# A change to a kernel

A Trainium2 kernel in raw Bass. Each change is traced through the code before it is run; then its result is given, and at the end why.

## The inputs

From the reference program:

~~~python
D_MODEL = 2048
BATCH = 1
SEQ = 256
DEPTH = 1
MIX_WIDTH = D_MODEL
RWKV_WIDTH = MIX_WIDTH // 2
CONV_WIDTH = MIX_WIDTH - RWKV_WIDTH
HEAD_DIM = 64
RWKV_HEADS = RWKV_WIDTH // HEAD_DIM
CONV_GROUPS = CONV_WIDTH // HEAD_DIM
CONV_K = 3
DECAY_LORA = max(32, int(round(1.8 * RWKV_WIDTH ** 0.5 / 32)) * 32)
AAA_LORA = max(32, int(round(1.8 * RWKV_WIDTH ** 0.5 / 32)) * 32)
GATE_LORA = max(32, int(round(0.6 * RWKV_WIDTH ** 0.8 / 32)) * 32)
RWKV_COLS = 3 * RWKV_WIDTH + DECAY_LORA + AAA_LORA + GATE_LORA
CONV_COLS = 3 * CONV_WIDTH
IN_COLS = RWKV_COLS + CONV_COLS
NORM_EPS = 1e-6
GN_EPS = 64e-5
PEER_HEADS = 8
N_KEYS = 128
N_EXPERTS = N_KEYS * N_KEYS
PEER_QUERY_DIM = 256
PEER_HALF = PEER_QUERY_DIM // 2
PEER_TOPK = 16
PEER_TOKEN_BLOCK = 128
kernel_name = 'hybrid_rwkv7_shortconv_peer_layer'
_drawn_inputs = setup_inputs
def setup_inputs(seed: int = 0) -> dict:
    key = jax.random.key(seed)
    ks = jax.random.split(key, 32)
    L, D = DEPTH, D_MODEL
    nrm = lambda k, shape, std: jax.random.normal(k, shape, jnp.float32) * std
    return {
        'x': nrm(ks[0], (BATCH, SEQ, D), 1.0),
        'c': nrm(ks[1], (BATCH, D), 1.0),
        'ada_w': nrm(ks[2], (L, D, 6 * D), 0.5 * D ** -0.5),
        'ada_b': nrm(ks[3], (L, 6 * D), 0.01),
        'pre_mix_w': 1.0 + nrm(ks[4], (L, D), 0.02),
        'post_mix_w': 1.0 + nrm(ks[5], (L, D), 0.02),
        'w_in': nrm(ks[6], (L, D, IN_COLS), D ** -0.5),
        'rwkv_mix': jax.random.uniform(ks[7], (L, RWKV_COLS), jnp.float32),
        'w0': -1.0 + nrm(ks[8], (L, RWKV_WIDTH), 0.5),
        'w_up': nrm(ks[9], (L, DECAY_LORA, RWKV_WIDTH), 0.1),
        'a0': nrm(ks[10], (L, RWKV_WIDTH), 0.1),
        'a_up': nrm(ks[11], (L, AAA_LORA, RWKV_WIDTH), 0.5 * AAA_LORA ** -0.5),
        'g_up': nrm(ks[12], (L, GATE_LORA, RWKV_WIDTH), GATE_LORA ** -0.5),
        'k_k': 0.85 + nrm(ks[13], (L, RWKV_WIDTH), 0.05),
        'k_a': 1.0 + nrm(ks[14], (L, RWKV_WIDTH), 0.05),
        'r_k': nrm(ks[15], (L, RWKV_HEADS, HEAD_DIM), 0.1),
        'ln_x_w': 1.0 + nrm(ks[16], (L, RWKV_WIDTH), 0.02),
        'ln_x_b': nrm(ks[17], (L, RWKV_WIDTH), 0.01),
        'conv_w': nrm(ks[18], (L, CONV_K, CONV_WIDTH), CONV_K ** -0.5),
        'conv_norm_w': 1.0 + nrm(ks[19], (L, CONV_WIDTH), 0.02),
        'w_out': nrm(ks[20], (L, MIX_WIDTH, D), MIX_WIDTH ** -0.5),
        'pre_ffn_w': 1.0 + nrm(ks[21], (L, D), 0.02),
        'post_ffn_w': 1.0 + nrm(ks[22], (L, D), 0.02),
        'w_q': nrm(ks[23], (L, D, PEER_HEADS * PEER_QUERY_DIM), D ** -0.5),
        'sub_keys_1': nrm(ks[24], (L, PEER_HEADS, N_KEYS, PEER_HALF), PEER_HALF ** -0.5),
        'sub_keys_2': nrm(ks[25], (L, PEER_HEADS, N_KEYS, PEER_HALF), PEER_HALF ** -0.5),
        'expert_u': nrm(ks[26], (L, N_EXPERTS, D), D ** -0.5),
        'expert_v': nrm(ks[27], (L, N_EXPERTS, D), (PEER_HEADS * PEER_TOPK) ** -0.5),
    }
def setup_inputs(seed=0):
    import zlib
    import numpy as np
    out = dict(_drawn_inputs(seed))
    spreads = {}
    factors = {'k_k': 2.943, 'ln_x_w': 3.373, 'ln_x_b': 5.758, 'post_ffn_w': 8.0}
    for name, (base, spread) in spreads.items():
        noise = np.random.default_rng([zlib.crc32(name.encode()), seed]).standard_normal(out[name].shape)
        drawn = base * np.exp(spread * noise) if base else spread * noise
        out[name] = __import__('jax').numpy.asarray(drawn.astype(out[name].dtype))
    for name, factor in factors.items():
        out[name] = (out[name] * factor).astype(out[name].dtype)
    return out
~~~

## The kernel

This version passes the check below. Parts that the changes do not touch are left out, as marked.

~~~python
from contextlib import ExitStack
import math
import numpy as np
import concourse.bass as bass
from concourse import mybir
ALU = mybir.AluOpType
ACT = mybir.ActivationFunctionType
AX = mybir.AxisListType
F32 = mybir.dt.float32
I32 = mybir.dt.int32
U32 = mybir.dt.uint32
BF16 = mybir.dt.bfloat16
P = 128
D = 2048
T = 256
TB = T // P
KC = D // P
VECS = 6
VEC_ORDER = (1, 0, 2, 3, 4, 5)
SL = 2048
RING = 8
GROUP = 512
KT = 4
TILES = KC // KT
ZS = T + 1
R, K, V, B, C, X_ = range(6)
WSLOTS = 6
LORA = 3
PAIRS = 8
PC = 16
MIX_R, MIX_K, MIX_V, W0, A0, K_K, K_A, R_K, LN_W, LN_B, CW0, CW1, CW2, CN = range(14)
CH = 64
NCH = T // CH
LEVELS = 6
DECAY = math.exp(-0.5)
HEADS, TOPK, NKEYS = 8, 16, 128
KTOP = HEADS * TOPK
ADA_SLOTS = 6
EG = 4
EW = D // EG
EK = KC // EG
EPOS = 8
A_BASE = 6
C_PMW, C_PFW, C_PG1, C_PG2, C_AB, C_C, C_ML, C_PP = 0, 16, 32, 48, 64, 160, 176, 180
NCOL = C_PP + PAIRS * PC
ACT_K = [k for k in range(KC) if k // 2 % 2 == 0]
VEC_K = [k for k in range(KC) if k // 2 % 2 == 1]
ACT_H = " ".join(f"h{k}" for k in ACT_K)
VEC_H = " ".join(f"h{k}" for k in VEC_K)
OUT_K = tuple(k for k in range(KC) if k % PAIRS != PAIRS - 1) + (PAIRS - 1, KC - 1)
OUT_BANKS = ((6, 7), (0, 1), (2, 3), (0, 1))
class Steps:
    def __init__(self, sem, names, lead=False):
        self.sem, self.names, self.per = sem, names.split(), len(names.split())
        assert len(set(self.names)) == self.per
        self.lead = self.per if lead else 0
        self.next = 0
    def at(self, name, i=0):
        return i * self.per + (self.lead + self.names.index(name) + 1)
    def done(self, ins, name):
        assert self.names[self.next % self.per] == name, (self.names[self.next % self.per], name)
        self.next += 1
        return ins.then_inc(self.sem, 1)
def build_layer(nc, x, cols, ada, w_in, w_tail, lora_up, keys,
                u_dense, u_rows, v_dense, v_rows, out):
    with ExitStack() as ctx:
        arena_size = 53200
        arena = ctx.enter_context(nc.sbuf_tensor("arena", [P, arena_size], F32))
        ps = ctx.enter_context(nc.psum_tensor("ps", [P, 4096], F32))
        top = [0]
        def take(n):
            a = top[0]
            top[0] += n
            assert top[0] <= arena_size, top[0]
            return a
        def view(a, *shape):
            n = int(np.prod(shape))
            v = arena[:, a:a + n]
            if len(shape) == 2:
                v = v.rearrange("p (a b) -> p a b", a=shape[0])
            if len(shape) == 3:
                v = v.rearrange("p (a b c) -> p a b c", a=shape[0], b=shape[1])
            return v
        def new(*shape):
            return view(take(int(np.prod(shape))), *shape)
        def sem(name):
            return ctx.enter_context(nc.semaphore(name))
        def bank(b, lo=0, hi=512):
            return ps[:, b * 512 + lo:b * 512 + hi]
        def pairs(b):
            return ps[:, b * 512:(b + 2) * 512].rearrange("p (a b) -> p a b", a=2)[:, :, 0:2 * (P + CH)].rearrange("p a (b c) -> p a b c", b=2)
        def bank3(b, n):
            return bank(b).rearrange("p (a b) -> p a b", a=n)
# ... lines 94 to 115 left out
        tz, sgz = new(T), new(2, T)
        kv = view(z_at, KC, P)
        acc_at = take(0)
        acc = new(D)
# ... lines 120 to 142 left out
        LT = new(NCH, P)
        LTm = [new(NCH, P) for _ in range(2)]
        X, XT, T1 = new(NCH, P), new(NCH, P), new(NCH, P)
        AKT = new(NCH, P)
        RBK = new(NCH, 2, CH)
        vtok, btok, ktok = new(NCH, P), new(NCH, P), new(NCH, P)
        UA = new(NCH, 2, P)
        QPb = new(NCH, 2, P)
        ET, Fw, St = new(2, P), new(3, P), new(2, P)
        top[0] = g_at
        xs = new(TB, D)
        mixrow = new(TB, D)
        gw1 = new(D)
        junk_at = take(0)
        junk = new(D)
        q_at = arena_size - 2 * TB * D
        assert take(0) <= q_at
        qT = view(q_at, KC, T)
        scores = [view(arena_size - (1 - b) * NKEYS * P - D, KC, NKEYS) for b in range(TB)]
        i32 = lambda v: v.bitcast(I32)
        u32 = lambda v: v.bitcast(U32)
        dense_at = arena_size - NKEYS * T
        half_at = [dense_at, dense_at + NKEYS * P]
        dense = view(dense_at, TB, NKEYS, P)
        top[0] = ring_at
        tile_at = [take(KU * P), take(KU * P)]
        top[0] = max(top[0], ring_at + SL)
        v16, i16 = new(2 * 2, TOPK), new(2 * 2, TOPK)
        iu = new(2 * 2, TOPK)
        repl_at = take(0)
        repl = new(D // 4)
        cand = new(2, TOPK * TOPK)
        hot = [view(repl_at, 4, P), view(repl_at + 4 * P, 4, P)]
        eq = new(2 * TOPK, TOPK)
        topv, pos, hi_u, lo_u, hi_f, lo_f = (new(2, TOPK) for _ in range(6))
        iota, minus_p = new(P), new(1)
        iota16 = iota[:, 0:TOPK]
        gsum, grec = new(HEADS), new(HEADS)
        idx = new(TB, KTOP)
# ... lines 182 to 186 left out
        row_at = take(0)
        u_row = [new(GU) for _ in range(UROWS)]
        tile_at += [take(KU * P), take(KU * P)]
        assert take(0) <= dense_at, (take(0), dense_at)
        u_tile = [view(a, KU, P) for a in tile_at]
        gate, idx1f, idx2f = (view(front_at + n * TB * KTOP, TB, KTOP) for n in range(3))
        val1T, wT = (view(front_at + (3 + n) * TB * KTOP, T) for n in range(2))
        q_slot = [ring[:, 7, :], view(yT_at, D), view(yT_at + D, D), gw1]
        total = [view(b * GU, GU) for b in range(TB)]
        v_row = [view(TB * GU, GU)] + [u_row[(n + TB * KTOP - UROWS) % UROWS] for n in range(UROWS)]
        spare = ring_at + 2 * KU * P
        assert spare + 2 * P <= ring_at + SL
        pick_w = [[eq[:, 8 * i:8 * (i + 1), :].rearrange("p a b -> p (a b)") for i in range(4)],
                  [view((TB + 1) * GU + i * P, P) for i in range(4)],
                  [idx1f[:, 0, :], view((TB + 1) * GU + 4 * P, P), view(spare, P), view(spare + P, P)]]
        assert (TB + 1) * GU + 5 * P <= KC * T
        gw2, xf = view(half_at[0], D), view(half_at[0] + D, TB, D)
        ff = [view(half_at[0] + (TB + 1) * D, D), view(half_at[1], D)]
        squares = view(half_at[1] + D, D)
        land = [sem(f"slot_landed{s}") for s in range(RING)]
        early_land = [sem(f"early_landed{s}") for s in range(ADA_SLOTS - 2)]
# ... lines 208 to 253 left out
        tile_ps, tile_out = sem("u_tile_product"), sem("u_tile_evacuated")
# ... lines 255 to 258 left out
        turned, turn_out = sem("one_hot_turned"), sem("turned_one_hot_evacuated")
        wT_ps, wT_out = sem("weights_turned"), sem("turned_weights_evacuated")
        vec_w = sem("weighted_one_hot")
        token_ps, token_out = sem("token_weights_ready"), sem("token_weights_evacuated")
        v_land = [sem(f"v_row_landed{s}") for s in range(len(v_row))]
        v_sum = sem("v_row_summed")
# ... lines 265 to 269 left out
        NADA = (VECS - 2) * KC
        def early_tile(q):
            n = q % ADA_SLOTS
            return (ring[:, WSLOTS + n, :], land[WSLOTS + n]) if n < 2 else (early[:, n - 2, :], early_land[n - 2])
        def early_free(eng, q):
            g, pos = divmod(q, EPOS)
            if pos == 0:
                eng.wait_ge(p0.sem, p0.at(f"w{g}"))
            eng.wait_ge(v0.sem, v0.at(f"d{g}_{pos}_1_1"))
        def sums(b):
            return ps[:, b * 5 * GROUP:b * 5 * GROUP + KU * P]
        def tile_of(a, n):
            return a[n] if isinstance(n, int) else a[bass.ds(n, 1)].rearrange("a p n -> p (a n)")
        @block.sync
        def _(sp):
# ... lines 285 to 332 left out
            def query_tile(q):
                sp.dma_start(q_slot[q % len(q_slot)], w_tail[22 + q]).then_inc(q_land[q % len(q_slot)], 16)
            def product_tile(j):
                sp.dma_start(u_tile[j % len(u_tile)].rearrange("p a b -> p (a b)"), u_dense[j]).then_inc(tile_land[j % len(u_tile)], 16)
            sp.wait_ge(w_used, WOUT + 16)
            sp.wait_ge(ada_used, NADA)
# ... lines 339 to 349 left out
            for j in range(4, NKEYS):
                sp.wait_ge(tile_ps, j - 3)
                product_tile(j)
            for j in range(NKEYS, 2 * NKEYS):
                sp.wait_ge(tile_ps, j - 3)
                sp.dma_start(u_tile[j % len(u_tile)].rearrange("p a b -> p (a b)"), v_dense[j - NKEYS]).then_inc(tile_land[j % len(u_tile)], 16)
                if j - 4 == NKEYS + (TB + 1) * D // P:
                    sp.wait_ge(stored, 16)
# ... lines 358 to 364 left out
        def _(pool):
            nconst = [0]
            def const(ins):
                nconst[0] += 1
                ins.then_inc(consts, 1)
            def after():
                pool.wait_ge(consts, nconst[0])
# ... lines 372 to 418 left out
            def next_a(j):
                for n, (name, d) in enumerate((("dr", dr), ("dk", dk), ("dv", dv))):
                    pool.wait_ge(z_out, j * 6 + (LORA + n + 1))
                    gn.done(tt(d, z[:, n, 0:T], z[:, n, 1:ZS], ALU.subtract), name)
                pool.wait_ge(vn.sem, vn.at("kkr", j))
                gn.done(tt(kk2, kkr, kkr, ALU.mult), "kk2")
            def next_b(j):
                pool.wait_ge(an.sem, an.at("Wi", j))
                pool.wait_ge(vn.sem, vn.at("kf", j))
                for h in range(2):
                    r = slice(h * 64, h * 64 + 64)
                    pool.wait_ge(gn.sem, gn.at(("kk2", "kb0")[h], j))
                    gn.done(tt(kb[r, :, r], kf[r, :].rearrange("p (c t) -> p c t", c=NCH),
                               Wi[r, :].rearrange("p (c t) -> p c t", c=NCH), ALU.mult), f"kb{h}")
                pool.wait_ge(gn.sem, gn.at("kb1", j))
                gn.done(tt(rt, zr.rearrange("p (c t) -> p c t", c=NCH), Wt.rearrange("p (c t) -> p c t", c=NCH), ALU.mult), "rt")
# ... lines 435 to 464 left out
            def gather(row, table, b, k, landed):
                nc.gpsimd.indirect_dma_start(
                    out=row, out_offset=None, in_=table[:, :],
                    in_offset=bass.IndirectOffsetOnAxis(ap=i32(idx[:, b, k:k + 1]), axis=0)).then_inc(landed, 16)
# ... lines 469 to 479 left out
            for n in range(TB * KTOP):
                b, k = divmod(n, KTOP)
                if n == 0:
                    pool.wait_ge(tile_ps, NKEYS)
                elif n < len(v_row):
                    pool.wait_ge(u_dot, TB * KTOP - UROWS + n)
                else:
                    pool.wait_ge(v_sum, n - len(v_row) + 1)
                gather(v_row[n % len(v_row)], v_rows, b, k, v_land[n % len(v_row)])
        def ring_junk(b):
            return yT.rearrange("p a b -> p (a b)")[:, b * D:(b + 1) * D]
        @block.scalar
        def _(act):
# ... lines 493 to 512 left out
            def z_copy(m, dst):
                act.wait_ge(w_used, m + 1)
                nc.scalar.activation(dst, bank(6 + z_bank[0] % 2, 0, T), ACT.Copy).then_inc(z_out, 1)
                z_bank[0] += 1
            def z_copy_first(m, dst):
                act.wait_ge(w_used, m + 1)
                nc.scalar.activation(dst, bank(m, 0, T), ACT.Copy).then_inc(z_out, 1)
            z_bank = [0]
            for n in range(LORA):
# ... lines 522 to 529 left out
            A = nc.scalar.activation
            flat = lambda v: v.rearrange("p a b -> p (a b)")
            def next_a(j, par):
                act.wait_ge(pn.sem, pn.at("wa", j))
                act.wait_ge(vn.sem, vn.at("npp", j))
                an.done(A(ewa[:, 0, :], bank(0, 0, T), ACT.Exp, bias=npp[:, W0:W0 + 1], scale=-1.0), "ew")
                an.done(A(ewa[:, 1, :], bank(0, T), ACT.Exp, bias=npp[:, A0:A0 + 1], scale=-1.0), "ea")
                act.wait_ge(pn.sem, pn.at("g", j))
                an.done(A(gT[par], bank(1, 0, T), ACT.Copy), "gT")
                act.wait_ge(vn.sem, vn.at("zv", j))
                for h in range(2):
                    r = slice(h * 64, h * 64 + 64)
                    an.done(A(vb[r, :, r], zv[r, :].rearrange("p (c t) -> p c t", c=NCH), ACT.Copy), f"vb{h}")
            def next_b(j):
                act.wait_ge(vn.sem, vn.at("cs", j))
                an.done(A(Wt, cs, ACT.Exp, scale=-DECAY), "Wt")
                an.done(A(Wi, cs, ACT.Exp, scale=DECAY), "Wi")
                act.wait_ge(vn.sem, vn.at("cse", j))
                an.done(A(We, cse, ACT.Exp, scale=-DECAY), "We")
                act.wait_ge(pn.sem, pn.at("kks", j))
                an.done(A(rn, bank(1, 0, T), ACT.Ln, bias=cst[:, 2:3]), "lnk")
                act.wait_ge(an.sem, an.at("lnk", j))
                an.done(A(rn, rn, ACT.Exp, scale=-0.5), "rn")
            def act_round(i, par, last):
                tiles = [0]
                def copies(point):
                    while not last and tiles[0] < TILES_AT[point]:
                        t = tiles[0]
                        if t == 3:
                            act.wait_ge(gm.sem, gm.at("cyb", i))
                        z_copy(i * 6 + (LORA + 6 + t), z[:, t, 1:ZS])
                        tiles[0] += 1
                def step(name, out, in_, func, **kw):
                    am.done(A(out, in_, func, **kw), name)
# ... lines 564 to 618 left out
            act.wait_ge(p2.sem, p2.at("gate1"))
            a2.done(nc.scalar.activation(gw1, ps[:, 1024:3072], ACT.Copy), "gw1")
            def mix_square(g, b):
                if g or b:
                    act.wait_ge(m_sq, 2 * g + b)
                nc.scalar.activation(junk[:, 0:GROUP], bank(OUT_BANKS[g][b]), ACT.Square, accum_out=ss[:, b * 4 + g:b * 4 + g + 1]).then_inc(m_sq, 1)
# ... lines 625 to 648 left out
                                             bias=modc[:, 3, k:k + 1], scale=s2c[:, k:k + 1]), f"h{k}")
            for g in range(4):
                act.wait_ge(w_used, WOUT + 16 + 4 * (g + 1))
                for h in range(2):
                    nc.scalar.activation(qT[:, 4 * g + 2 * h:4 * g + 2 * h + 2, :], bank3(2 * (g % 2) + h, 2), ACT.Copy).then_inc(q_out, 1)
                if g == 0:
                    act.wait_ge(p2.sem, p2.at("rows"))
                    a2.done(nc.scalar.activation(junk[:, 0:GU], ps[:, 2048:2048 + GU], ACT.Copy), "rows")
                if g == 0:
                    act.wait_ge(stored, 16)
                for b in range(TB):
                    act.wait_ge(sc_ps, 2 * g + b + 1)
                    nc.scalar.activation(scores[b][:, 4 * g:4 * g + 4, :], bank3(4 + 2 * (g % 2) + b, 4), ACT.Copy).then_inc(sc_out, 1)
            for j in range(NKEYS):
                act.wait_ge(tile_ps, j + 1)
                if j == (junk_at - half_at[1]) // P:
                    act.wait_ge(u_dot, EARLY)
                if j == NKEYS - D // P:
                    act.wait_ge(picked, 8)
                nc.scalar.activation(dense[:, :, j, :], bank(5 + j % 2, 0, T).rearrange("p (b t) -> p b t", b=TB), ACT.Copy).then_inc(tile_out, 1)
            act.wait_ge(idxT_ps, 1)
            nc.scalar.activation(idx2T, bank(7, 0, T), ACT.Copy).then_inc(idxT_out, 1)
            for c in range(2 * 4):
                b, g = divmod(c, 4)
                act.wait_ge(gates, c + 1)
                gv = gate[:, b, g * 2 * TOPK:(g + 1) * 2 * TOPK]
                nc.scalar.activation(gv, gv, ACT.Exp).then_inc(ar, 1)
            def one_hot(q):
                act.wait_ge(spread, q + 1)
                if q >= 2:
                    act.wait_ge(turned, q - 1)
                h = hot[q % 2].rearrange("p a b -> p (a b)")
                nc.scalar.activation(h, bank(0), ACT.Abs, bias=minus_p).then_inc(hot_out, 1)
                act.wait_ge(hot_out, 2 * q + 1)
                nc.scalar.activation(h, h, ACT.Relu, bias=ones[:, 0:1], scale=-1.0).then_inc(hot_out, 1)
            def by_token(q):
                b, t = divmod(4 * q, P)
                return dense[:, b, :, t:t + 4]
            def keep_turned(q):
                act.wait_ge(turned, q + 1)
                nc.scalar.activation(by_token(q), bank(7).rearrange("p (t k) -> p k t", t=4), ACT.Copy).then_inc(turn_out, 1)
            def keep_weights(q):
                act.wait_ge(token_ps, q + 1)
                nc.scalar.activation(by_token(q), bank(token_bank(q)).rearrange("p (t k) -> p k t", t=4), ACT.Copy).then_inc(token_out, 1)
            def gelu(b):
                act.wait_ge(act_done, b + 1)
                nc.scalar.activation(wv[:, b, :], actv[:, b, :], ACT.Gelu).then_inc(gelu_done, 1)
            def square(src, col, w):
                nc.scalar.activation(squares[:, 0:w], src, ACT.Square, accum_out=ss[:, col:col + 1]).then_inc(fin_a, 1)
            def norm(b, n):
                act.wait_ge(fin_a, n)
                nc.scalar.activation(ss[:, 14 + b:15 + b], ss[:, 8 + b:9 + b], ACT.Identity, bias=ss[:, 12 + b:13 + b]).then_inc(fin_a, 1)
                act.wait_ge(fin_a, 4 * (b + 1))
                nc.scalar.activation(lns[:, 12 + b:13 + b], ss[:, 14 + b:15 + b], ACT.Ln, bias=cst[:, 0:1], scale=1.0 / D).then_inc(fin_a, 1)
                act.wait_ge(fin_a, 4 * (b + 1) + 1)
                nc.scalar.activation(rstd[:, 12 + b:13 + b], lns[:, 12 + b:13 + b], ACT.Exp, scale=-0.5).then_inc(fin_a, 1)
            for q in range(T // 4):
                if q == P // 4 + 3:
                    gelu(0)
                one_hot(q)
                if q:
                    keep_turned(q - 1)
                if q > P // 4 + LAG:
                    keep_weights(q - P // 4 - LAG - 1)
            keep_turned(T // 4 - 1)
            for q in range(P // 4 - LAG - 1, P // 4):
                if q == P // 4 - LAG + 2:
                    gelu(1)
                keep_weights(q)
            nc.scalar.preload_act_table_set("natural_log_exp_and_others")
            for q in range(P // 4, T // 4):
                keep_weights(q)
            act.wait_ge(gw2_ps, 1)
            nc.scalar.activation(gw2[:, 0:3 * GROUP], ps[:, 2 * GROUP:5 * GROUP], ACT.Copy).then_inc(gw2_out, 1)
            nc.scalar.activation(gw2[:, 3 * GROUP:], bank(7), ACT.Copy).then_inc(gw2_out, 1)
            act.wait_ge(tile_ps, NKEYS + (D + GU) // P)
            act.wait_ge(v_sum, KTOP)
            square(total[0], 12, GU)
            act.wait_ge(fin_a, 1)
            act.wait_ge(tile_ps, 2 * NKEYS)
            square(sums(0), 8, KU * P)
            act.wait_ge(fin_a, 2)
            act.wait_ge(gated, 2)
            square(sums(1), 9, KU * P)
            norm(0, 2)
            act.wait_ge(v_sum, TB * KTOP)
            square(total[1], 13, GU)
            norm(1, 7)
        @block.tensor
        def _(pe):
            mm = nc.tensor.matmul
            def columns(v, out_bank, at):
                for k in range(KC):
                    last = mm(bank(out_bank, at + k, at + k + 1), v[:, k * P:(k + 1) * P], ones[:, 0:1], start=True, stop=True)
                return last
            pe.wait_ge(consts, NCONST)
            def direct(g):
# ... lines 746 to 757 left out
            def turn_sums(g):
                pe.wait_ge(v0.sem, v0.at(f"d{g}_{EPOS - 1}_1_1"))
                for v in range(2):
                    for c in range(EK):
                        last = mm(bank(6 + g % 2, v * EK + c, v * EK + c + 1), early_acc[:, g % 2, v, c * P:(c + 1) * P], ones[:, 0:1],
                                  start=False, stop=True, skip_group_check=True)
                p0.done(last, f"c{g}")
            def early_projection(k):
                pe.wait_ge(a0.sem, a0.at(f"h{k}"))
                for m in range(LORA + 3):
                    if k % (KC // 2) == 0:
                        pe.wait_ge(land[m], 16 * (k // (KC // 2) + 1))
                    mm(bank(m, 0, T), ring[:, m, k * P:(k + 1) * P], hT[:, k, :], start=(k == 0), stop=False)
# ... lines 771 to 792 left out
            def quarter(slot, b, q):
                eighth(slot, b, 2 * q)
                return eighth(slot, b, 2 * q + 1)
            def eighth(slot, b, e):
                w = ring[:, slot, :].rearrange("p (a b) -> p a b", a=KC)
                for k in range(2 * e, 2 * e + 2):
                    last = mm(bank(b, 0, T), w[:, k, :], hT[:, k, :], start=(k == 0), stop=(k == KC - 1))
                return last
            def first_quarter(n):
                m, q = LORA + 3 + n // 4, n % 4
                if q == 0:
                    pe.wait_ge(land[m % WSLOTS], 16 * (m // WSLOTS + 2))
                    if m >= WSLOTS + 2:
                        pe.wait_ge(z_out, m - 1)
                last = quarter(m % WSLOTS, 6 + m % 2, q)
                if q == 3:
                    last.then_inc(w_used, 1)
            pe.sem_inc(pn.sem, pn.lead)
            def next_a(j, first=False):
                pe.wait_ge(lw_in, j * 16 + 16)
                if first:
                    pe.wait_ge(a0.sem, a0.at("za"))
                mm(bank(0, 0, T), lw[:, 0, :], tz, start=True, stop=True)
                pn.done(mm(bank(0, T), lw[:, 1, :], tz, start=True, stop=True), "wa")
                if first:
                    first_quarter(0)
                    first_quarter(1)
                    pe.wait_ge(v0.sem, v0.at("sg"))
                mm(bank(1, 0, T), lw[:, 2, :], sgz[:, 0, :], start=True, stop=False)
                pn.done(mm(bank(1, 0, T), lw[:, 3, :], sgz[:, 1, :], start=False, stop=True), "g")
            def next_b(j):
                pe.wait_ge(gn.sem, gn.at("kk2", j))
                pe.wait_ge(an.sem, an.at("gT", j))
                pn.done(mm(bank(1, 0, T), bones, kk2, start=True, stop=True), "kks")
            def turn_half(h):
                for k in range(KC // 2):
                    last = nc.tensor.transpose(bank(2 + k // 4, k % 4 * P, k % 4 * P + P),
                                               acc[:, (h * KC // 2 + k) * P:(h * KC // 2 + k + 1) * P], ident)
                last.then_inc(mod_sum, 1)
            def out_block(g, n, b):
                m = WOUT + 4 * g + n // KT
                if n % KT == 0 and b == 0:
                    pe.wait_ge(land[m % WSLOTS], 16 * (m // WSLOTS + 2))
                w = ring[:, m % WSLOTS, n % KT * GROUP:(n % KT + 1) * GROUP]
                return mm(bank(OUT_BANKS[g][b]), yT[:, OUT_K[n], b * P:(b + 1) * P], w, start=(n == 0), stop=(n == KC - 1))
            def out_chunk(g, n):
                m = WOUT + 4 * g + n // KT
                for b in range(TB):
                    last = out_block(g, n, b)
                if n % KT == KT - 1:
                    last.then_inc(w_used, 1)
            def pe_round(i, par, last_round):
                S = pm
# ... lines 846 to 863 left out
                def blocks(b, l, r, name):
                    for c in range(NCH):
                        last = mm(bank(b, c * P, c * P + P), l[:, c, :], r[:, c, :], start=True, stop=True)
                    S.done(last, name)
                def turned(b, t, name):
                    for c in range(NCH):
                        last = nc.tensor.transpose(bank(b, c * P, c * P + P), t[:, c, :], ident)
                    S.done(last, name)
# ... lines 872 to 973 left out
            def groups(g, b0):
                for j in range(TILES):
# ... lines 976 to 979 left out
                    else:
                        pe.wait_ge(q_land[q % len(q_slot)], 16 * (q // len(q_slot) + 1))
                        w = q_slot[q % len(q_slot)].rearrange("p (a b) -> p a b", a=KT)
                    for kk in range(KT):
# ... lines 984 to 995 left out
            def rows(col, banks):
                for k in range(KC):
                    last = mm(bank(banks[k // 4], k % 4 * P, k % 4 * P + P), col[:, k:k + 1].broadcast_to([P, P]), ident, start=True, stop=True)
                return last
# ... lines 1000 to 1022 left out
            def turn_normed(b, k):
                return nc.tensor.transpose(bank(k // 2, k % 2 * T + b * P, k % 2 * T + b * P + P), mixrow[:, b, k * P:(k + 1) * P], ident)
            pe.wait_ge(v2.sem, v2.at("xn01"))
            pe.wait_ge(m_out, 8)
# ... lines 1027 to 1036 left out
            def score(g):
                pe.wait_ge(q_out, 2 * (g + 1))
                if g == 0:
                    pe.wait_ge(keys_in, 16)
                    pe.wait_ge(a2.sem, a2.at("rows"))
                for b in range(TB):
                    if g >= 2:
                        pe.wait_ge(sc_out, 2 * (g - 2) + b + 1)
                    for c in range(4 * g, 4 * g + 4):
                        last = mm(bank(4 + 2 * (g % 2) + b, (c % 4) * P, (c % 4) * P + P), qT[:, c, b * P:(b + 1) * P], kv[:, c, :], start=True, stop=True)
                    last.then_inc(sc_ps, 1)
            def h_rows(b, at):
                for k in range(KU, KC):
                    last = nc.tensor.transpose(ps[:, at + (k - KU) * P:at + (k - KU + 1) * P], h2T[:, k, b * P:(b + 1) * P], ident)
                return last
            for g in range(4):
                if g >= 2:
# ... lines 1054 to 1059 left out
            h_rows(0, 0)
            h_rows(1, GU).then_inc(h_ps, 1)
            pe.wait_ge(sc_out, 2 * 4)
            for j in range(NKEYS):
                pe.wait_ge(tile_land[j % len(u_tile)], 16 * (j // len(u_tile) + 1))
                if j >= 2:
                    pe.wait_ge(tile_out, j - 1)
                for k in range(KU):
                    last = mm(bank(5 + j % 2, 0, T), u_tile[j % len(u_tile)][:, k, :], h2T[:, k, :], start=(k == 0), stop=(k == KU - 1))
                last.then_inc(tile_ps, 1)
            pe.wait_ge(picked, 2 * 4)
            for b in range(TB):
                last = nc.tensor.transpose(bank(7, b * P, (b + 1) * P), idx2f[:, b, :], ident)
            last.then_inc(idxT_ps, 1)
            def spread_keys(q):
                if q >= 1:
                    pe.wait_ge(hot_out, 2 * q - 1)
                for i in range(4):
                    b, t = divmod(4 * q + i, P)
                    last = mm(bank(0, i * P, (i + 1) * P), ident_h[:, t:t + 1].broadcast_to([P, P]), idx1_h[b], start=True, stop=True)
                last.then_inc(spread, 1)
            def key_rows(q):
                if q < 2:
                    pe.wait_ge(tile_out, NKEYS)
                else:
                    pe.wait_ge(picked_out, 4 * (q - 1))
                pe.wait_ge(hot_out, 2 * q + 2)
                for i in range(4):
                    b, t = divmod(4 * q + i, P)
                    last = mm(bank(5 + q % 2, i * P, (i + 1) * P), hot[q % 2][:, i, :], dense[:, b, :, t], start=True, stop=True)
                last.then_inc(y_ps, 1)
            def turn_one_hot(q):
                pe.wait_ge(turn_out, q) if q else pe.wait_ge(idxT_out, 1)
                for i in range(4):
                    last = nc.tensor.transpose(bank(7, i * P, (i + 1) * P), hot[q % 2][:, i, :], ident)
                last.then_inc(turned, 1)
            def turn_products(b):
                pe.wait_ge(picked_out, (b + 1) * P)
                nc.tensor.transpose(bank(1 - b, 2 * P, 3 * P), val1T[:, b * P:(b + 1) * P], ident).then_inc(valT_ps, 1)
            def turn_weights(b):
                pe.wait_ge(wv_done, b + 1)
                nc.tensor.transpose(bank(1 - b, 3 * P, 4 * P), wv[:, b, :], ident).then_inc(wT_ps, 1)
            def token_weights(q):
                pe.wait_ge(vec_w, q + 1)
                pe.wait_ge(turn_out, q + 1)
                if token_before(q):
                    pe.wait_ge(token_out, token_before(q))
                for i in range(4):
                    b, t = divmod(4 * q + i, P)
                    last = mm(bank(token_bank(q), i * P, (i + 1) * P), dense[:, b, :, t], pick_w[q % len(pick_w)][i], start=True, stop=True)
                last.then_inc(token_ps, 1)
            pe.wait_ge(u_dot, KTOP)
            spread_keys(0)
            for q in range(T // 4):
                if q + 1 < T // 4:
                    spread_keys(q + 1)
                key_rows(q)
                turn_one_hot(q)
                if q == P // 4:
                    turn_products(0)
                if q == P // 4 + 3:
                    turn_weights(0)
                if q >= P // 4 + LAG:
                    token_weights(q - P // 4 - LAG)
            turn_products(1)
            for q in range(P // 4 - LAG, P // 4):
                token_weights(q)
            turn_weights(1)
            for q in range(P // 4, T // 4):
                token_weights(q)
            pe.wait_ge(token_out, T // 4)
            for j in range(NKEYS):
                s = (NKEYS + j) % len(u_tile)
                pe.wait_ge(tile_land[s], 16 * ((NKEYS + j) // len(u_tile) + 1))
                w = u_tile[s].rearrange("p a b -> p (a b)")
                for b in range(TB):
                    for lo, hi in ((0, GROUP), (GROUP, KU * P)):
                        last = mm(sums(b)[:, lo:hi], dense[:, b, j, :], w[:, lo:hi], start=(j == 0), stop=(j == NKEYS - 1))
                last.then_inc(tile_ps, 1)
                if j == D // P - 1:
                    rows(gcol[:, 1, :], (2, 3, 4, 7)).then_inc(gw2_ps, 1)
        @block.vector
        def _(dve):
            V = nc.vector
            tt, ts, stt = V.tensor_tensor, V.tensor_scalar, V.scalar_tensor_tensor
            dve.wait_ge(a0.sem, a0.at("expc"))
            v0.done(ts(tmp16, tmp16, 1.0, None, ALU.add), "den")
            dve.wait_ge(v0.sem, v0.at("den"))
            v0.done(V.reciprocal(tmp16, tmp16), "rec")
            dve.wait_ge(v0.sem, v0.at("rec"))
            v0.done(tt(silu_c, tmp16, colp[:, C_C:C_C + KC], ALU.mult), "silu")
            dve.wait_ge(v0.sem, v0.at("silu"))
            def ada_tile(dst, slot, k):
                if k == 0:
                    ins = ts(dst, ring[:, slot, :], silu_c[:, 0:1], None, ALU.mult)
                else:
                    ins = stt(dst, ring[:, slot, :], silu_c[:, k:k + 1], dst, ALU.mult, ALU.add)
                ins.then_inc(ada_used, 1)
            def early_sums(g, lo, hi):
                for pos in range(lo, hi):
                    q = g * EPOS + pos
                    tile, landed = early_tile(q)
# ... lines 1162 to 1175 left out
            def early_columns(g):
                b, c = 6 + g % 2, slice(g * EK, (g + 1) * EK)
                dve.wait_ge(p0.sem, p0.at(f"c{g}"))
                v0.done(tt(modc[:, 0, c], bank(b, 0, EK), colp[:, C_AB + g * EK:C_AB + (g + 1) * EK], ALU.add), f"m{g}")
                dve.wait_ge(v0.sem, v0.at(f"m{g}"))
                v0.done(stt(s1c[:, c], modc[:, 0, c], 1.0, colp[:, C_PMW + g * EK:C_PMW + (g + 1) * EK], ALU.add, ALU.mult), f"s{g}")
                v0.done(tt(modc[:, 1, c], bank(b, EK, 2 * EK), colp[:, C_AB + KC + g * EK:C_AB + KC + (g + 1) * EK], ALU.add), f"n{g}")
# ... lines 1183 to 1223 left out
            def next_b(j):
                dve.wait_ge(an.sem, an.at("ea", j))
                vn.done(ts(flat(ewa), flat(ewa), 1.0, None, ALU.add), "den")
                dve.wait_ge(vn.sem, vn.at("den", j))
                vn.done(V.reciprocal(flat(ewa), flat(ewa)), "sig")
                dve.wait_ge(vn.sem, vn.at("sig", j))
                vn.done(V.tensor_tensor_scan(cs, reset, ewa[:, 0, :], 0.0, ALU.mult, ALU.add), "cs")
                dve.wait_ge(vn.sem, vn.at("cs", j))
                vn.done(tt(cse, cs, ewa[:, 0, :], ALU.subtract), "cse")
# ... lines 1233 to 1249 left out
            def reduce_half(h, i):
                dve.wait_ge(mod_sum, i + h)
                V.tensor_reduce(modt[:, h * KC // 2:(h + 1) * KC // 2], ps[:, 1024:2048].rearrange("p (a b) -> p a b", b=P),
                                AX.X, ALU.add).then_inc(mod_red, 1)
            def vec_round(i, par, last):
                S = vm
# ... lines 1256 to 1258 left out
                def modulation():
                    n = tile[0]
                    k = 8 * par + n
                    dve.wait_ge(land[WSLOTS + n % 2], i * 64 + 16 * (A_BASE + n // 2 + 1))
                    if k:
                        dve.wait_ge(ada_used, i * 8 + n)
                    ada_tile(acc, WSLOTS + n % 2, k)
                    tile[0] += 1
# ... lines 1267 to 1338 left out
            def mix_gate(g, b):
                c = slice(g * GROUP, (g + 1) * GROUP)
                dve.wait_ge(m_sq, 2 * g + b + 1)
                tt(mixrow[:, b, c], bank(OUT_BANKS[g][b]), gw1[:, c], ALU.mult).then_inc(m_out, 1)
# ... lines 1343 to 1375 left out
            def r(ins):
                nr[0] += 1
                return ins.then_inc(vr, 1)
            def settle():
                dve.wait_ge(vr, nr[0])
            NEG = -3.0e38
            def top16(src, vals, where, rep, between):
                r(V.max(vals[:, 0:8], src))
                settle()
                r(V.max_index(where[:, 0:8], vals[:, 0:8], src))
                r(V.match_replace(rep, vals[:, 0:8], src, NEG))
                between()
                settle()
                r(V.max(vals[:, 8:16], rep))
                between()
                settle()
                r(V.max_index(where[:, 8:16], vals[:, 8:16], rep))
            def route(b, g, between=lambda: None):
# ... lines 1394 to 1415 left out
                for half, sel, dst in ((0, hi_f, idx1f), (1, lo_f, idx2f)):
# ... lines 1417 to 1427 left out
                    settle()
                stt(i32(idx[:, b, own]), idx1f[:, b, own], float(NKEYS), idx2f[:, b, own], ALU.mult, ALU.add).then_inc(picked, 1)
            def gate_sums(b):
                dve.wait_ge(ar, 4 * (b + 1))
                gb = gate[:, b, :].rearrange("p (h k) -> p h k", h=HEADS)
                r(V.tensor_reduce(gsum, gb, AX.X, ALU.add))
                settle()
                r(V.reciprocal(grec, gsum))
                settle()
                r(tt(gb, gb, grec.rearrange("p (a b) -> p a b", b=1).broadcast_to([P, HEADS, TOPK]), ALU.mult))
                settle()
            def dots(lo, hi):
                for n in range(lo, hi):
                    b, k = divmod(n, KTOP)
                    if n == EARLY:
                        dve.wait_ge(h_ps, 1)
                    row = u_row[n % UROWS]
                    dve.wait_ge(u_land[n % UROWS], 16 * (n // UROWS + 1))
                    h = junk[:, 0:GU] if n < EARLY else ps[:, b * GU:(b + 1) * GU]
                    stt(row, row, 1.0, h, ALU.mult, ALU.mult, accum_out=actv[:, b, k:k + 1]).then_inc(u_dot, 1)
            def pick(q):
                dve.wait_ge(y_ps, q + 1)
                for i in range(4):
                    t = 4 * q + i
                    keyed = bank(5 + q % 2, i * P, (i + 1) * P)
                    stt(keyed, iota, idx2T[:, t:t + 1], keyed, ALU.is_equal, ALU.mult, accum_out=val1T[:, t:t + 1]).then_inc(picked_out, 1)
# ... lines 1454 to 1459 left out
            def some_dots():
                calls[0] += 1
                if calls[0] % 14 % 4 != 3:
                    dots(ndot[0], ndot[0] + 2)
                    ndot[0] += 2
# ... lines 1465 to 1468 left out
            def activations(b):
                dve.wait_ge(u_dot, (b + 1) * KTOP)
                dve.wait_ge(valT_ps, b + 1)
                tt(actv[:, b, :], bank(1 - b, 2 * P, 3 * P), actv[:, b, :], ALU.add).then_inc(act_done, 1)
            def weights(b):
                dve.wait_ge(gelu_done, b + 1)
                tt(wv[:, b, :], wv[:, b, :], gate[:, b, :], ALU.mult).then_inc(wv_done, 1)
            def keep_weights(b):
                dve.wait_ge(wT_ps, b + 1)
                V.tensor_copy(wT[:, b * P:(b + 1) * P], bank(1 - b, 3 * P, 4 * P)).then_inc(wT_out, 1)
            def weigh(q):
                if q % (P // 4) == 0:
                    dve.wait_ge(wT_out, 4 * q // P + 1)
                if q >= len(pick_w):
                    dve.wait_ge(token_ps, q - len(pick_w) + 1)
                for i in range(4):
                    t = 4 * q + i
                    last = ts(pick_w[q % len(pick_w)][i], iota, idx2T[:, t:t + 1], wT[:, t:t + 1], ALU.is_equal, ALU.mult)
                last.then_inc(vec_w, 1)
            nsum = [0]
            def add_row():
                n = nsum[0]
                b, k = divmod(n, KTOP)
                dve.wait_ge(v_land[n % len(v_row)], 16 * (n // len(v_row) + 1))
                row, w = v_row[n % len(v_row)], wv[:, b, k:k + 1]
                if k == 0:
                    dve.wait_ge(wv_done, b + 1)
                    ts(total[b], row, w, None, ALU.mult).then_inc(v_sum, 1)
                else:
                    dve.wait_ge(v_sum, n)
                    stt(total[b], row, w, total[b], ALU.mult, ALU.add).then_inc(v_sum, 1)
                nsum[0] += 1
            def gate_sums_of(b):
                dve.wait_ge(tile_ps, 2 * NKEYS)
                tt(ff[b][:, 0:KU * P], sums(b), gw2[:, 0:KU * P], ALU.mult).then_inc(gated, 1)
            def gate_total(b):
                dve.wait_ge(v_sum, (b + 1) * KTOP)
                tt(ff[b][:, KU * P:], total[b], gw2[:, KU * P:], ALU.mult).then_inc(gated, 1)
            def finish(b):
                dve.wait_ge(fin_a, 4 * (b + 1) + 2)
                dve.wait_ge(gated, 3 + b)
                dve.wait_ge(x_in, 48)
                for c in OUT_COLS:
                    stt(xf[:, b, c], ff[b][:, c], rstd[:, 12 + b:13 + b], xf[:, b, c], ALU.mult, ALU.add).then_inc(fin_v, 1)
# ... lines 1513 to 1540 left out
            while nsum[0] < TB * KTOP - 2:
                if nsum[0] == KTOP + P // 2:
                    dve.wait_ge(tile_ps, NKEYS + (TB + 2) * D // P)
                    dve.wait_ge(gw2_out, 2)
                    gate_total(0)
# ... lines 1546 to 1554 left out
NCONST = 40
WOUT = LORA + 6 * PAIRS
FILL_AT = dict(atr=2, ktr=4, Xt0=5, T1_1=6, X1=7, Xt1=9, T1_2=10, X2=11, Xt2=13, T1_3=14, X3=15, Xt3=17, T1_4=18, X4=19, Xt4=21, T1_5=22, X5=24,
               qp=26, f=28, s2=30, s3=32, y=34, wa=38, end=48)
OUT_AT = dict(atr=0, ktr=0, Xt0=0, T1_1=1, X1=2, Xt1=2, T1_2=3, X2=4, Xt2=4, T1_3=5, X3=6, Xt3=6, T1_4=7, X4=8, Xt4=8, T1_5=9, X5=10,
              qp=10, f=11, s2=12, s3=12, y=12, wa=13, end=14)
TILES_AT = {"T1_1": 0, "T1_2": 1, "T1_3": 1, "T1_4": 2, "T1_5": 2, "qp": 3, "f": 3, "y": 4, "wa": 4, "end": 6}
KU = 7
GU = D - KU * P
UROWS = 6
EARLY = 48
LATE = TB * KTOP - 48
LAG = 6
ROWS_BEFORE = 4
OUT_COLS = (slice(0, KU * P), slice(KU * P, D))
def token_bank(q):
    return 1 if q < P // 4 - LAG else 5 + q % 2 if q < P // 4 else 2 + q % 3
def token_before(q):
    if q < P // 4 - LAG:
        return q
    if q < P // 4:
        return q - 1 if q >= P // 4 - LAG + 2 else 0
    return q - 2 if q >= P // 4 + 3 else 0
def kernel(x, c, ada_w, ada_b, pre_mix_w, post_mix_w, w_in, rwkv_mix, w0, w_up, a0, a_up, g_up, k_k, k_a, r_k,
           ln_x_w, ln_x_b, conv_w, conv_norm_w, w_out, pre_ffn_w, post_ffn_w, w_q, sub_keys_1, sub_keys_2,
# ... lines 1580 to 1582 left out
    f = lambda a: np.asarray(a)
    as_cols = lambda v: v.reshape(-1, P).T
    RW = 1024
    lora0 = 3 * RW
    wi = f(w_in)[0]
    ab = f(ada_b)[0].reshape(VECS, D)
    mix = f(rwkv_mix)[0]
    lmix = np.zeros(384, np.float32)
    lmix[:288] = mix[lora0:lora0 + 288]
    per = [mix[0:RW], mix[RW:2 * RW], mix[2 * RW:3 * RW], f(w0)[0], f(a0)[0], f(k_k)[0], f(k_a)[0], f(r_k)[0].reshape(-1),
           f(ln_x_w)[0], f(ln_x_b)[0], f(conv_w)[0, 0], f(conv_w)[0, 1], f(conv_w)[0, 2], f(conv_norm_w)[0],
           np.zeros(RW, np.float32), np.zeros(RW, np.float32)]
    pp = np.stack([as_cols(v) for v in per], 2).reshape(P, PAIRS * PC)
    cols = np.concatenate([as_cols(f(pre_mix_w)[0]), as_cols(f(pre_ffn_w)[0]), as_cols(f(post_mix_w)[0]), as_cols(f(post_ffn_w)[0]),
                           *(as_cols(ab[v]) for v in VEC_ORDER), as_cols(f(c)[0]), as_cols(lmix), np.zeros((P, 1), np.float32), pp], 1)
    ada = f(ada_w)[0].reshape(KC, P, VECS, D).transpose(2, 0, 1, 3)[list(VEC_ORDER)]
    ada = np.concatenate([ada[:2].reshape(2, EPOS, 2, P, EG, EW).transpose(4, 1, 3, 2, 0, 5).reshape(2 * KC, P, D),
                          ada[2:].reshape((VECS - 2) * KC, P, D)])
    def tiles(w, width, order=tuple(range(KC))):
        n = w.shape[1] // width
        return w.reshape(KC, P, n, width)[list(order)].reshape(TILES, KT, P, n, width).transpose(3, 0, 2, 1, 4).reshape(n * TILES, P, KT * width)
    lw = np.zeros((D, 384), np.float32)
    lw[:, :288] = wi[:, lora0:lora0 + 288]
    six = np.concatenate([wi[:, :lora0], wi[:, lora0 + 288:]], 1).reshape(D, 6, PAIRS, P).transpose(0, 2, 1, 3).reshape(D, 6 * PAIRS * P)
    w_main = np.concatenate([lw, six], 1).reshape(KC, P, WOUT, P).transpose(2, 1, 0, 3).reshape(WOUT, P, KC * P)
    up = np.zeros((4, P, RW), np.float32)
    up[0, 0:64] = f(w_up)[0]
    up[1, 64:P] = f(a_up)[0]
    up[2] = f(g_up)[0, 0:P]
    up[3, 0:32] = f(g_up)[0, P:]
    lora_up = up.reshape(4, P, PAIRS, P).transpose(2, 1, 0, 3).reshape(PAIRS, P, 4 * P)
    keys = np.stack([f(sub_keys_1)[0], f(sub_keys_2)[0]], 1).reshape(KC, NKEYS, P).transpose(2, 0, 1).reshape(P, KC * NKEYS)
    eu, ev = f(expert_u)[0], f(expert_v)[0]
    arrays = {
        "x": f(x)[0], "cols": cols, "ada": ada, "w_in": w_main,
        "w_tail": np.concatenate([tiles(f(w_out)[0], GROUP, OUT_K), tiles(f(w_q)[0], GROUP)]),
        "lora_up": lora_up, "keys": keys,
        "u_dense": eu[:, :KU * P].reshape(NKEYS, NKEYS, KU, P).transpose(1, 3, 2, 0).reshape(NKEYS, P, KU * NKEYS),
        "u_rows": eu[:, KU * P:],
        "v_dense": ev[:, :KU * P].reshape(NKEYS, NKEYS, KU * P).transpose(1, 0, 2), "v_rows": ev[:, KU * P:],
    }
    nc = bacc.Bacc("TRN2", target_bir_lowering=False, num_devices=1)
    ins, aps = {}, []
    for name, a in arrays.items():
        ins["in_" + name] = np.ascontiguousarray(a)
        aps.append(nc.dram_tensor("in_" + name, a.shape, F32, kind="ExternalInput").ap())
    out = nc.dram_tensor("out_0", (T, D), F32, kind="ExternalOutput").ap()
    build_layer(nc, *aps, out)
    r = run(nc, [ins], core_ids=[0])
    return r.results[0]["out_0"].reshape(1, T, D)
~~~

## The check

Each version is built for the chip and then run in the instruction-level simulator with its race detector on. The run must end, and the outputs must be finite and agree with the reference within bounds. A version can fail by a data race, a semaphore race, a deadlock, NaN or inf, wrong values, a read of memory that it has not written, or a refusal by the build. The simulator fills memory that was never written with NaN and refuses most reads of bytes that still belong to an earlier tile.

## Change 1, to the kernel above

~~~diff
--- before.py
+++ after.py
@@ -163,7 +163,7 @@
         u32 = lambda v: v.bitcast(U32)
         dense_at = arena_size - NKEYS * T
         half_at = [dense_at, dense_at + NKEYS * P]
-        dense = view(dense_at, TB, NKEYS, P)
+        dense = view(dense_at, TB, NKEYS // 2, 2 * P).rearrange("p b j (t e) -> p b j t e", e=2)
         top[0] = ring_at
         tile_at = [take(KU * P), take(KU * P)]
         top[0] = max(top[0], ring_at + SL)
@@ -661,11 +661,11 @@
                     nc.scalar.activation(scores[b][:, 4 * g:4 * g + 4, :], bank3(4 + 2 * (g % 2) + b, 4), ACT.Copy).then_inc(sc_out, 1)
             for j in range(NKEYS):
                 act.wait_ge(tile_ps, j + 1)
-                if j == (junk_at - half_at[1]) // P:
+                if j == (junk_at - half_at[1]) // (2 * P) * 2:
                     act.wait_ge(u_dot, EARLY)
                 if j == NKEYS - D // P:
                     act.wait_ge(picked, 8)
-                nc.scalar.activation(dense[:, :, j, :], bank(5 + j % 2, 0, T).rearrange("p (b t) -> p b t", b=TB), ACT.Copy).then_inc(tile_out, 1)
+                nc.scalar.activation(dense[:, :, j // 2, :, j % 2], bank(5 + j % 2, 0, T).rearrange("p (b t) -> p b t", b=TB), ACT.Copy).then_inc(tile_out, 1)
             act.wait_ge(idxT_ps, 1)
             nc.scalar.activation(idx2T, bank(7, 0, T), ACT.Copy).then_inc(idxT_out, 1)
             for c in range(2 * 4):
@@ -683,13 +683,13 @@
                 nc.scalar.activation(h, h, ACT.Relu, bias=ones[:, 0:1], scale=-1.0).then_inc(hot_out, 1)
             def by_token(q):
                 b, t = divmod(4 * q, P)
-                return dense[:, b, :, t:t + 4]
+                return dense[:, b, :, t:t + 4, :]
             def keep_turned(q):
                 act.wait_ge(turned, q + 1)
-                nc.scalar.activation(by_token(q), bank(7).rearrange("p (t k) -> p k t", t=4), ACT.Copy).then_inc(turn_out, 1)
+                nc.scalar.activation(by_token(q), bank(7).rearrange("p (t k e) -> p k t e", t=4, e=2), ACT.Copy).then_inc(turn_out, 1)
             def keep_weights(q):
                 act.wait_ge(token_ps, q + 1)
-                nc.scalar.activation(by_token(q), bank(token_bank(q)).rearrange("p (t k) -> p k t", t=4), ACT.Copy).then_inc(token_out, 1)
+                nc.scalar.activation(by_token(q), bank(token_bank(q)).rearrange("p (t k e) -> p k t e", t=4, e=2), ACT.Copy).then_inc(token_out, 1)
             def gelu(b):
                 act.wait_ge(act_done, b + 1)
                 nc.scalar.activation(wv[:, b, :], actv[:, b, :], ACT.Gelu).then_inc(gelu_done, 1)
@@ -1086,7 +1086,7 @@
                 pe.wait_ge(hot_out, 2 * q + 2)
                 for i in range(4):
                     b, t = divmod(4 * q + i, P)
-                    last = mm(bank(5 + q % 2, i * P, (i + 1) * P), hot[q % 2][:, i, :], dense[:, b, :, t], start=True, stop=True)
+                    last = mm(bank(5 + q % 2, i * P, (i + 1) * P), hot[q % 2][:, i, :], dense[:, b, :, t, :], start=True, stop=True)
                 last.then_inc(y_ps, 1)
             def turn_one_hot(q):
                 pe.wait_ge(turn_out, q) if q else pe.wait_ge(idxT_out, 1)
@@ -1106,7 +1106,7 @@
                     pe.wait_ge(token_out, token_before(q))
                 for i in range(4):
                     b, t = divmod(4 * q + i, P)
-                    last = mm(bank(token_bank(q), i * P, (i + 1) * P), dense[:, b, :, t], pick_w[q % len(pick_w)][i], start=True, stop=True)
+                    last = mm(bank(token_bank(q), i * P, (i + 1) * P), pick_w[q % len(pick_w)][i], dense[:, b, :, t, :], start=True, stop=True)
                 last.then_inc(token_ps, 1)
             pe.wait_ge(u_dot, KTOP)
             spread_keys(0)
@@ -1134,7 +1134,7 @@
                 w = u_tile[s].rearrange("p a b -> p (a b)")
                 for b in range(TB):
                     for lo, hi in ((0, GROUP), (GROUP, KU * P)):
-                        last = mm(sums(b)[:, lo:hi], dense[:, b, j, :], w[:, lo:hi], start=(j == 0), stop=(j == NKEYS - 1))
+                        last = mm(sums(b)[:, lo:hi], dense[:, b, j // 2, :, j % 2], w[:, lo:hi], start=(j == 0), stop=(j == NKEYS - 1))
                 last.then_inc(tile_ps, 1)
                 if j == D // P - 1:
                     rows(gcol[:, 1, :], (2, 3, 4, 7)).then_inc(gw2_ps, 1)
@@ -1619,7 +1619,7 @@
         "lora_up": lora_up, "keys": keys,
         "u_dense": eu[:, :KU * P].reshape(NKEYS, NKEYS, KU, P).transpose(1, 3, 2, 0).reshape(NKEYS, P, KU * NKEYS),
         "u_rows": eu[:, KU * P:],
-        "v_dense": ev[:, :KU * P].reshape(NKEYS, NKEYS, KU * P).transpose(1, 0, 2), "v_rows": ev[:, KU * P:],
+        "v_dense": ev[:, :KU * P].reshape(NKEYS, NKEYS, KU * P), "v_rows": ev[:, KU * P:],
     }
     nc = bacc.Bacc("TRN2", target_bir_lowering=False, num_devices=1)
     ins, aps = {}, []
~~~

### Trace

1. Hunks in order.
 - `dense` becomes five-dimensional, `[p, b, j//2, t, j%2]`, over the same words of `arena`.
 - The ACT loop over `NKEYS` moves its `u_dot` wait to an even j and writes `dense[:, :, j // 2, :, j % 2]`.
 - `by_token`, `keep_turned` and `keep_weights` use `[P, 64, 4, 2]` patterns, on bank 7 and `token_bank(q)`.
 - `key_rows` reads `dense[:, b, :, t, :]` as the moving operand.
 - `token_weights` swaps its stationary and moving operands.
 - The final sum loop reads `dense[:, b, j // 2, :, j % 2]`.
 - The host layout of `v_dense` loses its transpose.

2. Addresses. `dense_at` = 53200 - 32768 = 20432 and `half_at` = [20432, 36816]. In the old layout key j of half b held words 128j..128j+127 of the half. In the new one it holds words 256(j//2) + 2t + j%2. Keys 0 and 1 share words 0..255, keys 24 and 25 share words 3072..3327, and keys 126 and 127 share words 16128..16383. The total size is unchanged. An individual key now finishes only half of a 256-word block, so every gate that counts keys to free words has to be rechecked, and an odd count is suspect.

3. Gates on writing `dense` from the U tiles. Does ACT reach `junk` before `u_dot` is at `EARLY`? With off = `junk_at - half_at[1]`, the first pair touching `junk` is off // 256, and its first key is that times 2. This is the new expression `(junk_at - half_at[1]) // (2 * P) * 2`, so the wait comes in time. It comes at most one key earlier than before. The printed `dots` waits on `u_land` and, from `EARLY` on, `h_ps`. PE increments `h_ps` before its tile loop, so no printed line makes the early dots depend on that one key.
 The `scores` views start at 34768 and 51152, word 14336 of each half. `j == NKEYS - D // P` is 112, and 256 * 56 = 14336. The even boundary agrees, and `picked` 8 protects both.

4. ACT operand shapes. For the U copy, output and input are both `[P, 2, 128]`, with output step 2 inside the run. For `by_token(0)`, the output is `dense[:, 0, :, 0:4, :]`, `[P, 64, 4, 2]`. The input `"p (t k e) -> p k t e"` with t=4 and e=2 gives k=64 and the same shape. Element (k, t, e) comes from word 128t + 2k + e of the bank, which is key 2k+e of token t, and goes to word 256k + 2t + e of the half. At q=32, divmod(128, 128) gives b=1, t=0, and q=63 gives t=124..127. Partitions come from dim 0 only, with three free dimensions, inside the four-dimensional operand layout of the Trainium skill's SBUF page. The output dtype is fp32.

5. `key_rows`. The moving operand `dense[:, b, :, t, :]` walks 64 pairs with step 256 and then 2 with step 1, in key order 0, 1, 2..127. That is 128 columns for a 128-column output in one bank. The stationary operand `hot[q % 2][:, i, :]` is unchanged, so the product is [slot, key 2] as before.

6. `token_weights` and `v_dense` together. `hot` is [key 1, slot], and its transpose stored in `dense` is [slot, key 1]. `pick_w` is [slot, key 2]. A matmul computes `lhsT.T @ rhs` (the Trainium skill's "TensorE: Matmul & The Clock Gate"), so the new product is [key 2, key 1]. `keep_weights` stores it with key 2 on partitions and key 1 in the j position. The last loop then contracts over key 2 for j = key 1. `ev[:, :KU * P].reshape(NKEYS, NKEYS, KU * P)` is [key 1, key 2, column], so tile j has key 2 on partitions. Both sides swapped, and the values agree.
 The reuse waits still fit. The `pick_w` reuse waits `token_ps`, and `turn_out` at q+1 covers the moving operand.

7. `keep_weights` overwrites token columns of `dense`. Does it hit words of other tokens? Words 256k + 2t .. 256k + 2t + 7 for four tokens are disjoint from the neighbouring groups. The read of the same group is behind `token_ps` q+1. Closed.

8. Reuse of `dense` words during the last loop, where PE reads key j and increments `tile_ps` to 128 + j + 1.
 - `gw2` covers words 0..2047 of half 0. `gw2_ps` follows j = 15, and pairs 0..7 end at word 2047. Closed.
 - `xf` covers words 2048..6143 of half 0. The SP condition j - 4 = 128 + 48 follows `tile_ps` >= 177, which is keys 0..48 read. Pairs 0..23 end at 6143. Closed.
 - `ff[0]` ends at word 8191. `gate_total(0)` follows `tile_ps` >= 128 + 64, and pair 31 ends at 8191. Closed.
 - `ff[1]`, `gate_sums_of` and the other `square(sums(..))` calls: the printed waits for `2 * NKEYS` stand before `gate_sums_of` and the squares of sums. No early use is printed.

9. The remaining one is `square(total[0], 12, GU)`. It writes `squares[:, 0:w]`, with `squares = view(half_at[1] + D, D)` and GU = 2048 - 896 = 1152. That is words 2048..3199 of half 1. Its gate is `act.wait_ge(tile_ps, NKEYS + (D + GU) // P)` = 128 + 25 = 153, reached when PE has finished key j = 24. In the old layout keys 0..24 end exactly at word 3199, so the gate sufficed. In the new layout words 3072..3199 belong to pair 12, tokens 0..63, and their odd words hold key 25. PE reads key 25 as `dense[:, 1, 12, :, 1]`, words 3073, 3075 .. 3327, in the iteration after the increment to 153. ACT may write words 3073..3199 at the same time or before.

10. Does another wait order ACT behind key 25? The preceding ACT waits are `gw2_ps` (after j = 15) and `v_sum` >= `KTOP`. `v_sum` 128 is produced by `add_row` for rows 0..127, which wait `v_land`, `wv_done` and earlier `v_sum`. The gathers behind them wait `tile_ps` >= 128, `u_dot` or `v_sum`. The DVE wait for `tile_ps` 192 sits at `nsum[0] == KTOP + P // 2` = 192, after `v_sum` has reached 128. Lines 1513 to 1540 are left out and are not guessed at. On the printed lines nothing reaches key 25. The V tiles and PE continue with no wait on `fin_a`, so the opposite order is not enforced either.

11. Weighing. The index algebra, the operand swap and the host array are consistent, and every even gate survives. The odd count of 25 is the fault: a write of `squares` by ACT against PE's read of key 25's odd words, with no semaphore between. If the write won, token weights of half 1 would be corrupted too, but the missing order is met first. The forecast is a data race in SBUF between ACT and PE.

Verdict before the run: it fails with a data race (chance of passing: 7 in 100).

### Result

The version failed with a data race.

~~~text
RaceCondition: Single-core race (core 0)
WRITE(arena) without proper synchronization with prior op READ(arena) which is PE instruction #4513, but this WRITE is only synchronized with PE instructions through #4509.
Prior Instruction I-9970 :  PE Matmult out=[dt.float32@ps_set+3072:[[4096, 128], [1, 384]]] in=[dt.float32@arena_set+7684:[[53200, 128], [1, 384]], dt.float32@arena_set+39889:[[53200, 128], [2, 128]]] start_tensor_calc=False stop_tensor_calc=False tile_size=(128, 128) tile_position=(0, 0)  update:S[u_tile_product]++1
Current Instruction I-5023 : ACT Activation wait:S[v_row_summed]>=128 out=[dt.float32@arena_set+38864:[[53200, 128], [1, 1152]], dt.float32@arena_set+6212:[[53200, 128], [1, 1]]] in=[dt.float32@arena_set:[[53200, 128], [1, 1152]], 0, 1, 0] func=ActivationFunctionType.Square  update:S[act_final]++1
~~~

## Trying a fix

Step 9 found it. The write at 38864 is `squares`, 1152 words; the read at 39889, step 2, is key 25 of half 1, matmul #4513. `NKEYS + (D + GU) // P` stops at 153, matching #4509. The repair must round up to whole pairs: 154.

~~~diff
--- before.py
+++ after.py
@@ -722,5 +722,5 @@
             nc.scalar.activation(gw2[:, 0:3 * GROUP], ps[:, 2 * GROUP:5 * GROUP], ACT.Copy).then_inc(gw2_out, 1)
             nc.scalar.activation(gw2[:, 3 * GROUP:], bank(7), ACT.Copy).then_inc(gw2_out, 1)
-            act.wait_ge(tile_ps, NKEYS + (D + GU) // P)
+            act.wait_ge(tile_ps, NKEYS + (D + GU + 2 * P - 1) // (2 * P) * 2)
             act.wait_ge(v_sum, KTOP)
             square(total[0], 12, GU)
~~~

The count becomes 128 + 3455 // 256 * 2 = 154, so key 25 is read before `squares` is written, and pair 12 covers all words through 3327. PE and SP need no `fin_a` for that tile, so no wait cycle appears. The other printed gates, 16, 49 and 64 keys, cover whole pairs of their regions. The remaining risk is a key count in a left-out line or a value fault that the race hid. Chance of passing: 90 in 100.

The patched version passed the check.

The patched version passed, so the check met no race or value fault once the count was 154; it was not run on a chip. The patch cures the fault. It gives up one key of overlap: `square(total[0], 12, GU)` now also waits for the read of key 25. Nothing else of the change is lost, and the printed code shows no other place to mend. That no wait cycle appears was argued from printed lines, and the run bears it out.

## Why change 1 failed

A write must be ordered behind an earlier read of the same words by another engine. The message reports a breach of this, and the Trainium skill's "Trainium Architecture — The Big Picture" calls unsynced concurrent access a real hazard. Before the change, keys 0..24 ended exactly at word 3199, so the same count protected these words. After it, the odd words 3073..3199 hold key 25, which PE has not yet read at that count.

On a chip, an early write could replace key 25's weights for tokens 0..63 of half 1 before PE reads them (not run).

The trace in hindsight. The forecast was right. Step 9 decided it, with the count, the words of `squares` and the start of key 25's read. Step 10 found no printed wait that covers key 25 and noted lines 1513 to 1540 as left out; the message's limit of PE #4509 settles that doubt. The patched version changes only this wait, so its pass also supports steps 3 to 8, where the index patterns, the swapped operands, the new `v_dense` order and the other gates were closed. The trace named no second fault, and the run showed none.

To carry over. When a layout change interleaves two rows in one block, recompute every wait that turns a count of consumed rows into a range of free words. An odd count leaves the partner row unread inside the last block. This is a fault where the freed range reaches into that block, as at 25 keys, and none where it ends before it, as with the 49 keys read before `xf`.
